# A change to a kernel

A Trainium2 kernel in Tile for eight cores. Each change is traced through the code before it is run; then its result is given, and at the end why.

## The inputs

From the reference program:

~~~python
D_MODEL = 1024
BATCH = 1
SEQ = 2048
DEPTH = 1
D_SSM = D_MODEL
SSM_HEAD_DIM = 64
SSM_HEADS = D_SSM // SSM_HEAD_DIM
SSM_GROUPS = 2
SSM_STATE = 128
CONV_WIDTH = 5
CHUNK = 128
D_XBC = D_SSM + 2 * SSM_GROUPS * SSM_STATE
ATTN_HEAD_DIM = 64
ATTN_HEADS = D_MODEL // ATTN_HEAD_DIM
ATTN_KV_HEADS = 4
D_ATTN = ATTN_HEADS * ATTN_HEAD_DIM
D_KV = ATTN_KV_HEADS * ATTN_HEAD_DIM
WINDOW = 128
BLOCK = 128
D_MIX = D_SSM + D_ATTN
D_FF = 4 * D_MODEL
EPS = 1e-6
IN_SIZES = (D_SSM, D_XBC, 2 * SSM_HEADS, D_ATTN, D_KV, D_KV)
D_IN = sum(IN_SIZES)
IN_OFFSETS = tuple(int(o) for o in np.cumsum(IN_SIZES)[:-1])
kernel_name = "hybrid_ssd_swa_encoder_layer"
_drawn_inputs = setup_float32
def setup_float32(seed: int = 0) -> dict:
    key = jax.random.key(0)
    ks = jax.random.split(key, 18)
    f32 = jnp.float32
    nrm = lambda k, shape, scale: jax.random.normal(k, shape, f32) * scale
    gain = lambda k, shape: 1.0 + 0.05 * jax.random.normal(k, shape, f32)
    dt0 = jnp.exp(jax.random.uniform(ks[5], (DEPTH, 2, SSM_HEADS), f32,
                                     jnp.log(1e-3), jnp.log(1e-1)))
    dt_bias = dt0 + jnp.log(-jnp.expm1(-dt0))
    a_log = jnp.log(jax.random.uniform(ks[6], (DEPTH, 2, SSM_HEADS), f32, 1.0, 16.0))
    return {
        "x": nrm(ks[0], (BATCH, SEQ, D_MODEL), 1.0),
        "norm_mix_pre": gain(ks[1], (DEPTH, D_MODEL)),
        "w_in": nrm(ks[2], (DEPTH, D_MODEL, D_IN), D_MODEL ** -0.5),
        "conv_w": nrm(ks[3], (DEPTH, CONV_WIDTH, D_XBC), CONV_WIDTH ** -0.5),
        "conv_b": nrm(ks[4], (DEPTH, D_XBC), 0.01),
        "dt_bias": dt_bias,
        "a_log": a_log,
        "d_skip": gain(ks[7], (DEPTH, SSM_HEADS)),
        "ssm_norm": gain(ks[8], (DEPTH, D_SSM)),
        "attn_sink": nrm(ks[9], (DEPTH, ATTN_HEADS), 0.5),
        "w_out": nrm(ks[10], (DEPTH, D_MIX, D_MODEL), D_MIX ** -0.5),
        "norm_mix_post": gain(ks[11], (DEPTH, D_MODEL)),
        "norm_mlp_pre": gain(ks[12], (DEPTH, D_MODEL)),
        "w_up": nrm(ks[13], (DEPTH, D_MODEL, D_FF), D_MODEL ** -0.5),
        "w_down": nrm(ks[14], (DEPTH, D_FF, D_MODEL), D_FF ** -0.5),
        "norm_mlp_post": gain(ks[15], (DEPTH, D_MODEL)),
    }
def setup_float32(seed=0):
    import zlib
    import numpy as np
    out = dict(_drawn_inputs(seed))
    spreads = {}
    factors = {'conv_b': 4.877, 'd_skip': 3.48, 'attn_sink': 8.0}
    for name, (base, spread) in spreads.items():
        noise = np.random.default_rng([zlib.crc32(name.encode()), seed]).standard_normal(out[name].shape)
        drawn = base * np.exp(spread * noise) if base else spread * noise
        out[name] = __import__('jax').numpy.asarray(drawn.astype(out[name].dtype))
    for name, factor in factors.items():
        out[name] = (out[name] * factor).astype(out[name].dtype)
    return out
def setup_inputs():
    return {k: jnp.asarray(v).astype(jnp.bfloat16) for k, v in setup_float32(0).items()}
~~~

## The kernel

This version passes the check below.

~~~python
import numpy as np
import ml_dtypes
import concourse.bass as bass
import concourse.tile as tile
from concourse import mybir
AF = mybir.ActivationFunctionType
OP = mybir.AluOpType
BF = mybir.dt.bfloat16
FH = mybir.dt.float16
F32 = mybir.dt.float32
EPS = 1e-6
D = 1024
NH = 16
def input_shard_spec():
    return {}
def _consts():
    i = np.arange(128)
    le = (i[:, None] <= i[None, :]).astype(np.float64)
    ge = (i[:, None] >= i[None, :]).astype(np.float64)
    lt = (i[:, None] < i[None, :]).astype(np.float64)
    gt = (i[:, None] > i[None, :]).astype(np.float64)
    cb = np.eye(128).astype(ml_dtypes.bfloat16)
    ch = np.concatenate([gt, lt, le, ge, np.ones((128, 128))], 1).astype(np.float16)
    q = i[:, None]
    k = np.arange(384)[None, :]
    dist = np.abs(k - 128 - q)
    pc = np.zeros((8, 128, 2, 384), np.float32)
    fl = np.ones((8, 128, 20), np.float32)
    for r in range(8):
        for c in range(2):
            key = (2 * r + c) * 128 + k - 128
            ok = (dist <= 128) & (key >= 0) & (key < 2048)
            pc[r, :, c] = np.where(ok, -dist, -(2.0 ** 30))
    for h in range(NH):
        slope = 2.0 ** (-8.0 * (h + 1) / NH)
        fl[:, (h % 2) * 64:(h % 2) * 64 + 64, 4 + h // 2] = 0.125 / slope
    fl[:, :, 12:] = -0.5
    fl[0, :, 0] = 0.0
    fl[7, :, 3] = 0.0
    return cb, ch, pc.astype(ml_dtypes.bfloat16), fl
def kernel(tc, ins, outs):
    nc = tc.nc
    V, S, G, T = nc.vector, nc.scalar, nc.gpsimd, nc.tensor
    cbn, chn, pcn, fln = _consts()
    cb_d = nc.inline_tensor(cbn, "c_bf")
    ch_d = nc.inline_tensor(chn, "c_fh")
    pc_d = nc.inline_tensor(pcn, "c_dist")
    fl_d = nc.inline_tensor(fln, "c_flag")
    from contextlib import ExitStack
    st = ExitStack()
    wp = st.enter_context(tc.tile_pool(name="w", bufs=6))
    cp = st.enter_context(tc.tile_pool(name="const", bufs=1))
    ps = st.enter_context(tc.psum_pool(name="ps", bufs=8))
    NB = {"pj": 2, "at": 3, "sd": 3}
    def psum(tag, shape, dt=F32, name="ps"):
        return ps.tile(shape, dt, name=name, tag=tag, bufs=NB[tag])
    def flat(ap):
        return ap.rearrange("p a b -> p (a b)")
    p_small = st.enter_context(tc.tile_pool(name="small", bufs=4))
    p1c = ExitStack()
    p1 = p1c.enter_context(tc.tile_pool(name="p1", bufs=1))
    p1r = p1c.enter_context(tc.tile_pool(name="p1r", bufs=2))
    wi, wo, wu, wd = ins["w_in"][0], ins["w_out"][0], ins["w_up"][0], ins["w_down"][0]
    def w_load(src, n, name):
        k = src.shape[0] // 128
        t = wp.tile([128, k, n], BF, name=name, tag="w")
        nc.sync.dma_start(out=t[:], in_=src.rearrange("(c p) n -> p c n", p=128))
        return t
    hT = p1.tile([128, 8, 512], BF, name="hT")
    pid = nc.sync.partition_id()
    x = ins["x"]
    def k2tile(shape, name, dt=BF):
        return p1.tile(shape, dt, name=name, tag="k2", bufs=9)
    xt = [cp.tile([128, D], BF, name=f"x{j}") if j in (1, 2) else k2tile([128, D], f"x{j}") for j in range(4)]
    offs = [(pid * 256 + 1920) % 2048, pid * 256, pid * 256 + 128, (pid * 256 + 256) % 2048]
    vec = cp.tile([84, 128], BF, name="vec")
    nc.scalar.dma_start(out=vec[0:8, :], in_=ins["norm_mix_pre"][0].rearrange("(c p) -> c p", p=128))
    cb = cp.tile([128, 128], BF, name="cb")
    nc.scalar.dma_start(out=cb[:], in_=cb_d[:, :])
    nc.scalar.dma_start(out=vec[8:68, :], in_=ins["conv_w"][0].rearrange("t (c p) -> (t c) p", p=128))
    nc.scalar.dma_start(out=vec[68:76, :], in_=ins["ssm_norm"][0].rearrange("(c p) -> c p", p=128))
    nc.scalar.dma_start(out=vec[76:84, :], in_=ins["norm_mlp_pre"][0].rearrange("(c p) -> c p", p=128))
    for j in (1, 2):
        nc.sync.dma_start(out=xt[j][:], in_=x[0, bass.ds(offs[j], 128), :])
    flag = cp.tile([128, 20], F32, name="flag")
    nc.sync.dma_start(out=flag[:], in_=fl_d[bass.ds(pid, 1)].rearrange("a p n -> p (a n)"))
    for j in (0, 3):
        nc.sync.dma_start(out=xt[j][:], in_=x[0, bass.ds(offs[j], 128), :])
    ident = cb[:, 0:128]
    nhalf = flag[:, 12:20]
    w_dt = cp.tile([128, 8, 32], BF, name="w_dt")
    nc.sync.dma_start(out=w_dt[:], in_=wi[:, 2560:2592].rearrange("(c p) n -> p c n", p=128))
    def bc_load(name, ap, n, dt=BF):
        t = cp.tile([128, n], dt, name=name)
        nc.scalar.dma_start(out=t[:], in_=ap.partition_broadcast(128))
        return t
    dtb = bc_load("dtb", ins["dt_bias"][0].rearrange("a h -> (a h)"), 32)
    alg = bc_load("alg", ins["a_log"][0].rearrange("a h -> (a h)"), 32)
    w_q = [w_load(wi[:, 2592 + 512 * i:3104 + 512 * i], 512, f"w_q{i}") for i in range(2)]
    ch = cp.tile([128, 640], FH, name="ch")
    nc.scalar.dma_start(out=ch[:], in_=ch_d[:, :])
    gt_h, lt_h, le_h, ge_h, ones_h = (ch[:, 128 * i:128 * i + 128] for i in range(5))
    w_kv = w_load(wi[:, 3616:4128], 512, "w_kv")
    dist = cp.tile([128, 2, 384], BF, name="dist")
    nc.sync.dma_start(out=dist[:], in_=pc_d[bass.ds(pid, 1)].rearrange("a p c n -> p (a c) n"))
    snk = bc_load("snk", ins["attn_sink"][0], NH)
    w_bc = w_load(wi[:, 2048:2560], 512, "w_bc")
    cbr = p1.tile([12, 128], BF, name="cbr")
    nc.scalar.dma_start(out=cbr[:], in_=ins["conv_b"][0].rearrange("(c p) -> c p", p=128))
    V.tensor_scalar(cbr[:], cbr[:], 0.5, None, op0=OP.mult)
    dsk = bc_load("dsk", ins["d_skip"][0], NH)
    w_xs = [w_load(wi[:, 1024 + 512 * i:1536 + 512 * i], 512, f"w_xs{i}") for i in range(2)]
    w_z = [w_load(wi[:, 512 * i:512 * i + 512], 512, f"w_z{i}") for i in range(2)]
    wpost = cp.tile([128, D], BF, name="wpost")
    nc.sync.dma_start(out=wpost[:], in_=ins["norm_mix_post"][0].partition_broadcast(128))
    w_o = [w_load(wo[512 * i:512 * i + 512, :], D, f"w_o{i}") for i in (2, 3, 0, 1)]
    vps = psum("sd", [128, 84], BF, "vps")
    T.transpose(vps[:], vec[:], ident[0:84, 0:84])
    vecT = cp.tile([128, 84], F32, name="vecT")
    V.tensor_copy(vecT[:], vps[:])
    nmix, nssm, nmlp = vecT[:, 0:8], vecT[:, 68:76], vecT[:, 76:84]
    cwh = cp.tile([128, 60], F32, name="cwh")
    V.tensor_scalar(cwh[:], vecT[:, 8:68], 0.5, None, op0=OP.mult)
    def rstd_of(ss, name, scale=1.0 / D, eps=EPS, n=1):
        v = p_small.tile([128, n], F32, name=name + "v", tag="rs_v")
        V.tensor_scalar(v[:], ss, scale, eps, op0=OP.mult, op1=OP.add)
        r = p_small.tile([128, n], F32, name=name + "r", tag="rs_r")
        G.tensor_tensor(r[:], v[:], nhalf[:, 0:n], op=OP.pow)
        return r
    hts = [k2tile([128, D], f"h{j}") for j in range(4)]
    for pair in ((1, 2), (0, 3)):
        for j in pair:
            ss = p_small.tile([128, 1], F32, name=f"ss{j}", tag="ss")
            junk = p1r.tile([128, D], BF, name=f"junk{j}", tag="r2", bufs=3)
            if j in (1, 0):
                S.activation(junk[:], xt[j][:], AF.Square, accum_out=ss[:])
            else:
                V.scalar_tensor_tensor(junk[:], xt[j][:], 1.0, xt[j][:], op0=OP.mult, op1=OP.mult, accum_out=ss[:])
            r = rstd_of(ss[:], f"rx{j}")
            if j in (0, 3):
                V.tensor_scalar(hts[j][:], xt[j][:], r[:], flag[:, j:j + 1], op0=OP.mult, op1=OP.mult)
            else:
                V.tensor_scalar(hts[j][:], xt[j][:], r[:], None, op0=OP.mult)
        for cc_ in range(2):
            tp_ = psum("at", [128, 4, 2, 128], BF, f"hps{pair[0]}{cc_}")
            for c4 in range(4):
                c = 4 * cc_ + c4
                for n, j in enumerate(pair):
                    T.transpose(tp_[:, c4, n, :], hts[j][:, 128 * c:128 * c + 128], ident)
                if pair[0] == 1:
                    dst, src = hT[:, c, 128:384], flat(tp_[:, c4])
                else:
                    dst, src = hT[:, c, :].rearrange("p (a b) -> p a b", b=128)[:, 0::3, :], tp_[:, c4]
                if c % 2 == 0:
                    V.tensor_scalar(dst, src, nmix[:, c:c + 1], None, op0=OP.mult)
                else:
                    S.activation(dst, src, AF.Copy, scale=nmix[:, c:c + 1])
    dps = psum("sd", [128, 2, 32], F32, "dps")
    for t in range(2):
        for c in range(8):
            T.matmul(dps[:, t, :], hT[:, c, 128 + 128 * t:256 + 128 * t], w_dt[:, c, :], start=c == 0, stop=c == 7)
    qT = p1.tile([128, 8, 256], BF, name="qT")
    for i in range(8):
        pp = psum("pj", [128, 256], F32, f"qps{i}")
        for c in range(8):
            T.matmul(pp[:], w_q[i // 4][:, c, 128 * (i % 4):128 * (i % 4) + 128], hT[:, c, 128:384], start=c == 0, stop=c == 7)
        S.activation(qT[:, i, :], pp[:], AF.Copy, scale=flag[:, 4 + i:5 + i])
    kT = p1.tile([128, 4, 512], BF, name="kT")
    for gp in range(2):
        pp = psum("pj", [128, 512], F32, f"kps{gp}")
        for c in range(8):
            T.matmul(pp[:], w_kv[:, c, 128 * gp:128 * gp + 128], hT[:, c, :], start=c == 0, stop=c == 7)
        V.tensor_copy(kT[0:64, 2 * gp, :], pp[0:64, :])
        V.tensor_copy(kT[64:128, 2 * gp + 1, :], pp[64:128, :])
        G.dma_start(out=kT[64:128, 2 * gp, :], in_=kT[0:64, 2 * gp, :])
        G.dma_start(out=kT[0:64, 2 * gp + 1, :], in_=kT[64:128, 2 * gp + 1, :])
    vt = p1.tile([128, 4, 4, 65], BF, name="vt")
    V.memset(vt[:, :, :, 64:65], 1.0)
    for j in range(4):
        pp = psum("pj", [128, 4, 64], F32, f"vps{j}")
        for c in range(8):
            T.matmul(flat(pp[:]), hT[:, c, 128 * j:128 * j + 128], w_kv[:, c, 256:512], start=c == 0, stop=c == 7)
        S.copy(vt[:, j, :, 0:64], pp[:])
    u = p1.tile([128, 2, 32], F32, name="u")
    V.tensor_tensor(u[:], dps[:], dtb[:].unsqueeze(1).to_broadcast([128, 2, 32]), op=OP.add)
    au = p1.tile([128, 2, 32], F32, name="au")
    S.activation(au[:], u[:], AF.Abs)
    S.activation(au[:], au[:], AF.Exp, scale=-1.0)
    S.activation(au[:], au[:], AF.Ln, bias=1.0)
    dt = p1.tile([128, 2, 32], F32, name="dt")
    V.scalar_tensor_tensor(dt[:], u[:], 0.0, au[:], op0=OP.max, op1=OP.add)
    aexp = p1.tile([128, 32], F32, name="aexp")
    S.activation(aexp[:], alg[:], AF.Exp)
    dA0 = p1.tile([128, 2, 32], F32, name="dA0")
    V.scalar_tensor_tensor(dA0[:], dt[:], -1.0, aexp[:].unsqueeze(1).to_broadcast([128, 2, 32]), op0=OP.mult, op1=OP.mult)
    dA = p1.tile([128, 2, 32], FH, name="dA")
    V.tensor_scalar(dA[:], dA0[:], -60000.0, None, op0=OP.max)
    dAf = p1.tile([128, 2, 32], F32, name="dAf")
    V.tensor_copy(dAf[:], dA[:])
    nsnk = p1.tile([128, NH], F32, name="nsnk")
    V.tensor_scalar(nsnk[:], snk[:], -1.0, None, op0=OP.mult)
    dec = p1.tile([128, 2, 96], F32, name="dec")
    for c in range(2):
        eps_ = psum("sd", [128, 96], F32, f"eps{c}")
        T.matmul(eps_[:, 0:16], le_h, dA[:, c, 0:16], start=True, stop=True)
        T.matmul(eps_[:, 16:32], ge_h, dA[:, c, 16:32], start=True, stop=True)
        T.matmul(eps_[:, 32:48], gt_h, dA[:, c, 0:16], start=True, stop=True)
        T.matmul(eps_[:, 48:64], lt_h, dA[:, c, 16:32], start=True, stop=True)
        T.matmul(eps_[:, 64:96], ones_h, dA[:, c, :], start=True, stop=True)
        S.activation(dec[:, c, :], eps_[:], AF.Exp)
    wfb = p1.tile([128, 2, 32], F32, name="wfb")
    V.tensor_tensor(wfb[:], dec[:, :, 32:64], dt[:], op=OP.mult)
    mixT = cp.tile([128, 16, 256], BF, name="mixT")
    bcn = p1.tile([128, 4, 256], BF, name="bcn")
    xs = p1.tile([128, 8, 256], BF, name="xs")
    def attention(c, gs):
        for g in gs:
            nm = p1r.tile([128, 4], F32, name=f"nm{c}{g}", tag="nm")
            P = p1r.tile([128, 4, 384], BF, name=f"P{c}{g}", tag="P", bufs=2)
            for j in range(4):
                h = 4 * g + j
                hs = slice(64 * (h % 2), 64 * (h % 2) + 64)
                slope = 2.0 ** (-8.0 * (h + 1) / NH)
                sp = psum("at", [128, 384], F32, f"sp{c}{h}")
                T.matmul(sp[:], qT[hs, h // 2, 128 * c:128 * c + 128], kT[hs, g, 128 * c:128 * c + 384], start=True, stop=True)
                sb = p1r.tile([128, 384], F32, name=f"sb{c}{h}", tag="sb", bufs=2)
                V.tensor_tensor_reduce(sb[:], sp[:], dist[:, c, :], -slope, nsnk[:, h:h + 1], OP.add, OP.min, nm[:, j:j + 1])
                S.activation(P[:, j, :], sb[:], AF.Exp, bias=nm[:, j:j + 1], scale=-1.0)
            es = p1r.tile([128, 4], F32, name=f"es{c}{g}", tag="es")
            G.tensor_tensor(es[:], nm[:], snk[:, 4 * g:4 * g + 4], op=OP.add)
            S.activation(es[:], es[:], AF.Exp)
            PT = p1r.tile([128, 4, 3, 128], BF, name=f"PT{c}{g}", tag="PT", bufs=2)
            for jj in range(2):
                tp_ = psum("at", [128, 2, 3, 128], BF, f"ptp{c}{g}{jj}")
                for j in range(2):
                    for kb in range(3):
                        T.transpose(tp_[:, j, kb, :], P[:, 2 * jj + j, 128 * kb:128 * kb + 128], ident)
                o, i_ = PT[:, 2 * jj:2 * jj + 2].rearrange("p a b c -> p (a b c)"), tp_[:].rearrange("p a b c -> p (a b c)")
                if jj == 0:
                    V.tensor_copy(o, i_)
                else:
                    S.copy(o, i_)
            op_ = psum("at", [128, 4, 65], F32, f"op{c}{g}")
            for j in range(4):
                for kb in range(3):
                    T.matmul(op_[:, j, :], PT[:, j, kb, :], vt[:, c + kb, g, :], start=kb == 0, stop=kb == 2)
            den = p1r.tile([128, 4], F32, name=f"den{c}{g}", tag="den")
            V.tensor_tensor(den[:], es[:], op_[:, :, 64], op=OP.add)
            V.reciprocal(den[:], den[:])
            ya = p1r.tile([128, 256], BF, name=f"ya{c}{g}", tag="ya")
            V.tensor_tensor(ya[:].rearrange("p (j d) -> p j d", j=4), op_[:, :, 0:64],
                            den[:].unsqueeze(2).to_broadcast([128, 4, 64]), op=OP.mult)
            yp = psum("at", [128, 2, 128], BF, f"yap{c}{g}")
            for ct in range(2):
                T.transpose(yp[:, ct, :], ya[:, 128 * ct:128 * ct + 128], ident)
            S.copy(mixT[:, 8 + 2 * g:10 + 2 * g, 128 * c:128 * c + 128], yp[:])
    diags = {}
    def diag_of(ct):
        dg = p1.tile([128, 5, 128], BF, name=f"diag{ct}", tag="diag", bufs=4)
        for tp in range(5):
            sc = cwh[:, tp * 12 + ct:tp * 12 + ct + 1]
            if tp % 2 == 1:
                V.tensor_scalar(dg[:, tp, :], ident, sc, None, op0=OP.mult)
            else:
                G.tensor_scalar(dg[:, tp, :], ident, sc, 1.0, op0=OP.mult, op1=OP.mult)
        return dg
    def xbc(ct):
        if ct >= 8:
            w, o = w_bc, (ct - 8) * 128
        else:
            w, o = w_xs[ct // 4], (ct % 4) * 128
        dg = diag_of(ct)
        pp = psum("pj", [128, 260], F32, f"xbc{ct}")
        for c in range(8):
            T.matmul(pp[:], w[:, c, o:o + 128], hT[:, c, 126:386], start=c == 0, stop=c == 7)
        xb = p1r.tile([128, 260], BF, name=f"xb{ct}", tag="xb", bufs=3)
        if ct % 2 == 0:
            V.tensor_copy(xb[:], pp[:])
        else:
            S.copy(xb[:], pp[:])
        cps = psum("sd", [128, 256], F32, f"cps{ct}")
        for tp in range(5):
            T.matmul(cps[:], dg[:, tp, :], xb[:, tp:tp + 256], start=tp == 0, stop=False)
        T.matmul(cps[:], cbr[:], ident[0:12, ct:ct + 1].to_broadcast([12, 256]), start=False, stop=True)
        th = p1r.tile([128, 256], BF, name=f"th{ct}", tag="th", bufs=2)
        S.activation(th[:], cps[:], AF.Tanh)
        dst = bcn[:, ct - 8, :] if ct >= 8 else xs[:, ct, :]
        V.scalar_tensor_tensor(dst, th[:], 1.0, cps[:], op0=OP.add, op1=OP.mult)
    attention(0, range(4))
    for ct in (8, 9, 10, 11, 0, 1, 2, 3, 4, 5, 6, 7):
        xbc(ct)
    XF, XB, XSK, CBm = [], [], [], []
    snd = p1.tile([128, 8, 264], BF, name="snd", tag="snd")
    s0 = p1.tile([128, 2, 1024], BF, name="s0")
    Bt, XW, X = [], [], []
    for c in range(2):
        sl = slice(128 * c, 128 * c + 128)
        btp = psum("sd", [128, 256], BF, f"btp{c}")
        for g in range(2):
            T.transpose(btp[:, 128 * g:128 * g + 128], bcn[:, g, sl], ident)
        bt = p1.tile([128, 256], BF, name=f"bt{c}")
        V.tensor_copy(bt[:], btp[:])
        Bt.append(bt)
        cbp = psum("sd", [128, 2, 128], F32, f"cbp{c}")
        for g in range(2):
            T.matmul(cbp[:, g, :], bcn[:, g, sl], bcn[:, 2 + g, sl], start=True, stop=True)
        cbm = p1.tile([128, 2, 2, 128], BF, name=f"cbm{c}")
        V.tensor_tensor(cbm[:, 0], cbp[:], le_h.unsqueeze(1).to_broadcast([128, 2, 128]), op=OP.mult)
        V.tensor_tensor(cbm[:, 1], cbp[:], ge_h.unsqueeze(1).to_broadcast([128, 2, 128]), op=OP.mult)
        CBm.append(cbm)
    def xmul(eng, c, coef, nm):
        t = k2tile([128, NH, 64], f"{nm}{c}")
        eng.tensor_tensor(t[:], X[c][:], coef.unsqueeze(2).to_broadcast([128, NH, 64]), op=OP.mult)
        return t
    for c in range(2):
        sl = slice(128 * c, 128 * c + 128)
        xp = psum("sd", [128, 1024], BF, f"xp{c}")
        for ct in range(8):
            T.transpose(xp[:, 128 * ct:128 * ct + 128], xs[:, ct, sl], ident)
        t = k2tile([128, NH, 64], f"X{c}")
        S.copy(t[:].rearrange("p h d -> p (h d)"), xp[:])
        X.append(t)
        XW.append((xmul(V, c, wfb[:, c, 0:16], "xwf"), xmul(G, c, wfb[:, c, 16:32], "xwb")))
    for c in range(2):
        XF.append(xmul(G, c, dt[:, c, 0:16], "xf"))
        XB.append(xmul(G, c, dt[:, c, 16:32], "xb_"))
        XSK.append(xmul(G, c, dsk[:], "xsk"))
    sndv = snd[:, :, 0:256].rearrange("p r (d f) -> p r d f", d=2)
    for d in range(2):
        first, second = (0, 1) if d == 0 else (1, 0)
        for g in range(2):
            fa = psum("sd", [128, 8, 64], F32, f"sa{d}{g}")
            T.matmul(flat(fa[:]), Bt[first][:, 128 * g:128 * g + 128], flat(XW[first][d][:, 8 * g:8 * g + 8, :]), start=True, stop=True)
            fb = psum("sd", [128, 8, 64], F32, f"sb{d}{g}")
            T.matmul(flat(fb[:]), Bt[second][:, 128 * g:128 * g + 128], flat(XW[second][d][:, 8 * g:8 * g + 8, :]), start=True, stop=True)
            S.copy(s0[:, d, 512 * g:512 * g + 512], flat(fa[:]))
            tm = p1r.tile([128, 8, 64], F32, name=f"stm{d}{g}", tag="yt0", bufs=1)
            V.tensor_tensor(tm[:], fa[:],
                            dec[:, second, 64 + 16 * d + 8 * g:64 + 16 * d + 8 * g + 8].unsqueeze(2).to_broadcast([128, 8, 64]),
                            op=OP.mult)
            V.tensor_tensor(sndv[:, 4 * g:4 * g + 4, d, :], tm[:].rearrange("p (r a) b -> p r (a b)", a=2),
                            fb[:].rearrange("p (r a) b -> p r (a b)", a=2), op=OP.add)
    dprod = p1.tile([128, 2, 16], F32, name="dprod")
    V.tensor_tensor(flat(dprod[:]), dec[:, 0, 64:96], dec[:, 1, 64:96], op=OP.mult)
    dpv = dprod[:].rearrange("p d (r a) -> p r d a", a=2)
    dhi = snd[:, :, 256:260].rearrange("p r (d a) -> p r d a", d=2)
    V.tensor_copy(dhi, dpv)
    V.tensor_tensor(snd[:, :, 260:264].rearrange("p r (d a) -> p r d a", d=2), dpv, dhi, op=OP.subtract)
    rcv = p1.tile([128, 8, 264], BF, name="rcv")
    grp = [list(range(8))]
    with tc.collective(replica_groups=grp, shared_outs=[rcv[:]], sems=1) as cc:
        (sem,) = cc.sems
        cc.remote_dma_broadcast_einops(rcv[:], snd[:], remote_sem=sem, rearrange="R p S f -> S p R f")
        cc.wait_inc(sem, 16, acquire=[rcv[:]])
    ret = p1.tile([128, 8, 2, 2, 64], BF, name="ret", tag="snd")
    V.memset(ret[:, 0, 0], 0.0)
    V.memset(ret[:, 7, 1], 0.0)
    rv = rcv[:, :, 0:256].rearrange("p r (d a f) -> p r d a f", d=2, a=2)
    rdt = p1.tile([128, 8, 4], F32, name="rdt")
    V.tensor_tensor(rdt[:], rcv[:, :, 256:260], rcv[:, :, 260:264], op=OP.add)
    rd = rdt[:].rearrange("p r (d a) -> p r d a", d=2)
    prev = [None, None]
    for i in range(7):
        cur = p1r.tile([128, 2, 2, 64], F32, name=f"pf{i}", tag="pf", bufs=2)
        for d in range(2):
            r = i if d == 0 else 7 - i
            for a in range(2):
                if i == 0:
                    V.tensor_copy(cur[:, d, a], rv[:, r, d, a])
                else:
                    V.scalar_tensor_tensor(cur[:, d, a], prev[:, d, a], rd[:, r, d, a:a + 1], rv[:, r, d, a],
                                           op0=OP.mult, op1=OP.add)
        prev = cur
        G.tensor_copy(ret[:, i + 1, 0], cur[:, 0])
        G.tensor_copy(ret[:, 6 - i, 1], cur[:, 1])
    rcv2 = p1.tile([128, 8, 256], BF, name="rcv2")
    with tc.collective(replica_groups=grp, shared_outs=[rcv2[:]], sems=1) as cc:
        (sem,) = cc.sems
        cc.remote_dma_broadcast_einops(rcv2[:], ret[:].rearrange("p r d a f -> p r (d a f)"), remote_sem=sem,
                                       rearrange="R p S f -> S p R f")
        cc.wait_inc(sem, 16, acquire=[rcv2[:]])
    pv = rcv2[:].rearrange("p r (d f) -> p r d f", d=2)
    prevs = [[None, None], [None, None]]
    for d in range(2):
        first, second = (0, 1) if d == 0 else (1, 0)
        prevs[d][first] = pv[:, :, d, :]
        pn = p1.tile([128, 8, 128], BF, name=f"pn{d}")
        for g in range(2):
            t = p1.tile([128, 4, 2, 64], F32, name=f"pt{d}{g}", tag="pt")
            V.tensor_tensor(t[:], pv[:, 4 * g:4 * g + 4, d, :].rearrange("p r (a f) -> p r a f", a=2),
                            dec[:, first, 64 + 16 * d + 8 * g:72 + 16 * d + 8 * g].rearrange("p (r a) -> p r a", a=2).unsqueeze(3).to_broadcast([128, 4, 2, 64]),
                            op=OP.mult)
            V.tensor_tensor(flat(pn[:, 4 * g:4 * g + 4, :]), t[:].rearrange("p a b c -> p (a b c)"),
                            s0[:, d, 512 * g:512 * g + 512], op=OP.add)
        prevs[d][second] = pn[:]
    zg = [p1.tile([128, D], BF, name=f"zg{t}") for t in range(2)]
    def gate(t):
        for i in range(2):
            pp = psum("pj", [128, 512], F32, f"zps{t}{i}")
            for c in range(8):
                T.matmul(pp[:], hT[:, c, 128 + 128 * t:256 + 128 * t], w_z[i][:, c, :], start=c == 0, stop=c == 7)
            th = p1r.tile([128, 512], BF, name=f"zth{t}{i}", tag="zth", bufs=1)
            S.activation(th[:], pp[:], AF.Tanh, scale=0.5)
            V.scalar_tensor_tensor(zg[t][:, 512 * i:512 * i + 512], th[:], 1.0, pp[:], op0=OP.add, op1=OP.mult)
    def ssd_out(c):
        sl = slice(128 * c, 128 * c + 128)
        yzt = p1r.tile([128, NH, 64], BF, name=f"yz{c}", tag="r2", bufs=3)
        for g in range(2):
            hh = slice(8 * g, 8 * g + 8)
            yp = psum("sd", [128, 8, 64], F32, f"yp{c}{g}")
            T.matmul(flat(yp[:]), ident, flat(XSK[c][:, hh, :]), start=True, stop=False)
            for q in range(2):
                h0 = 8 * g + 4 * q
                rf = p1r.tile([128, 4, 128], FH, name=f"rf{c}{h0}", tag="rf", bufs=2)
                rb = p1r.tile([128, 4, 128], FH, name=f"rb{c}{h0}", tag="rb", bufs=2)
                for j in range(4):
                    sf, sb_ = dAf[:, c, h0 + j:h0 + j + 1], dAf[:, c, 16 + h0 + j:17 + h0 + j]
                    if j == 0:
                        V.tensor_scalar(rf[:, j, :], le_h, sf, None, op0=OP.mult)
                    else:
                        G.tensor_scalar(rf[:, j, :], le_h, sf, 1.0, op0=OP.mult, op1=OP.mult)
                    G.tensor_scalar(rb[:, j, :], ge_h, sb_, 1.0, op0=OP.mult, op1=OP.mult)
                ep = psum("sd", [128, 4, 128], F32, f"ep{c}{h0}")
                T.matmul(flat(ep[:]), gt_h, flat(rf[:]), start=True, stop=False)
                T.matmul(flat(ep[:]), lt_h, flat(rb[:]), start=False, stop=True)
                L = p1r.tile([128, 4, 128], BF, name=f"L{c}{h0}", tag="L", bufs=2)
                S.activation(L[:], ep[:], AF.Exp)
                Mf = p1r.tile([128, 4, 128], BF, name=f"Mf{c}{h0}", tag="Mf", bufs=2)
                Mb = p1r.tile([128, 4, 128], BF, name=f"Mb{c}{h0}", tag="Mb", bufs=2)
                V.tensor_tensor(Mf[:], L[:], CBm[c][:, 0, g, :].unsqueeze(1).to_broadcast([128, 4, 128]), op=OP.mult)
                V.tensor_tensor(Mb[:], L[:], CBm[c][:, 1, g, :].unsqueeze(1).to_broadcast([128, 4, 128]), op=OP.mult)
                for j in range(4):
                    h = h0 + j
                    T.matmul(yp[:, 4 * q + j, :], Mf[:, j, :], XF[c][:, h, :], start=False, stop=False)
                    T.matmul(yp[:, 4 * q + j, :], Mb[:, j, :], XB[c][:, h, :], start=False, stop=(q == 1 and j == 3))
            ts = []
            for d in range(2):
                op_ = psum("pj", [128, 8, 64], F32, f"yo{c}{g}{d}")
                T.matmul(flat(op_[:]), bcn[:, 2 + g, sl], prevs[d][c][:, 4 * g:4 * g + 4, :], start=True, stop=True)
                ef = dec[:, c, 16 * d + 8 * g:16 * d + 8 * g + 8].unsqueeze(2).to_broadcast([128, 8, 64])
                t = p1r.tile([128, 8, 64], BF if d else F32, name=f"yt{c}{g}{d}", tag=f"yt{d}", bufs=1)
                if d == 0:
                    V.tensor_tensor(t[:], op_[:], ef, op=OP.mult)
                else:
                    tc_ = p1r.tile([128, 8, 64], BF, name=f"yc{c}{g}", tag="yc", bufs=1)
                    S.copy(tc_[:], op_[:])
                    G.tensor_tensor(t[:], tc_[:], ef, op=OP.mult)
                ts.append(t)
            V.tensor_tensor(ts[0][:], ts[0][:], yp[:], op=OP.add)
            yb = p1r.tile([128, 8, 64], BF, name=f"yb{c}{g}", tag="yb", bufs=1)
            G.tensor_tensor(yb[:], ts[1][:], ts[0][:], op=OP.add)
            V.tensor_tensor(yzt[:, hh, :], yb[:], zg[c][:].rearrange("p (h d) -> p h d", d=64)[:, hh, :], op=OP.mult)
        ss = p_small.tile([128, 1], F32, name=f"yss{c}", tag="ss")
        junk = p1r.tile([128, D], BF, name=f"yjunk{c}", tag="r2", bufs=3)
        S.activation(junk[:], flat(yzt[:]), AF.Square, accum_out=ss[:])
        r = rstd_of(ss[:], f"ry{c}", scale=1.0 / D, eps=4 * EPS)
        yn = p1r.tile([128, D], BF, name=f"yn{c}", tag="r2", bufs=3)
        V.tensor_scalar(yn[:], flat(yzt[:]), r[:], None, op0=OP.mult)
        yp2 = psum("sd", [128, 8, 128], BF, f"ysp{c}")
        for ct in range(8):
            T.transpose(yp2[:, ct, :], yn[:, 128 * ct:128 * ct + 128], ident)
        V.tensor_tensor(mixT[:, 0:8, sl], yp2[:], nssm.unsqueeze(2).to_broadcast([128, 8, 128]), op=OP.mult)
    x1 = [cp.tile([128, D], F32, name=f"x1_{t}") for t in range(2)]
    h2T = cp.tile([128, 8, 256], BF, name="h2T")
    def post(t, halves, wb, resid, out_t, nm, nbuf=2):
        ss2 = p_small.tile([128, 2], F32, name=f"{nm}ss{t}", tag="ss2")
        pws = []
        for i in range(2):
            jk = cp.tile([128, 512], BF, name=f"{nm}jk{t}{i}", tag="h2")
            S.activation(jk[:], halves[i][:], AF.Square, accum_out=ss2[:, i:i + 1])
            pw = cp.tile([128, 512], F32, name=f"{nm}pw{t}{i}", tag="pw", bufs=2)
            V.tensor_tensor(pw[:], halves[i][:], wb[:, 512 * i:512 * i + 512], op=OP.mult)
            pws.append(pw)
        ss = p_small.tile([128, 1], F32, name=f"{nm}s{t}", tag="ss")
        V.tensor_tensor(ss[:], ss2[:, 0:1], ss2[:, 1:2], op=OP.add)
        r = rstd_of(ss[:], f"{nm}r{t}")
        for i in range(2):
            s = slice(512 * i, 512 * i + 512)
            V.scalar_tensor_tensor(out_t[:, s], pws[i][:], r[:], resid[:, s], op0=OP.mult, op1=OP.add)
    def mix_out(t):
        tk = slice(128 * t, 128 * t + 128)
        halves = []
        for i in range(2):
            pp = psum("pj", [128, 512], F32, f"mx{t}{i}")
            for n, k in enumerate([8, 9, 10, 11, 12, 13, 14, 15, 0, 1, 2, 3, 4, 5, 6, 7]):
                T.matmul(pp[:], mixT[:, k, tk], w_o[n // 4][:, n % 4, 512 * i:512 * i + 512], start=n == 0, stop=n == 15)
            halves.append(pp)
        post(t, halves, wpost, xt[1 + t], x1[t], "mx")
        ss2 = p_small.tile([128, 2], F32, name=f"h2ss{t}", tag="ss2")
        for i in range(2):
            jk = cp.tile([128, 512], BF, name=f"h2jk{t}{i}", tag="h2")
            S.activation(jk[:], x1[t][:, 512 * i:512 * i + 512], AF.Square, accum_out=ss2[:, i:i + 1])
        ss = p_small.tile([128, 1], F32, name=f"h2s{t}", tag="ss")
        V.tensor_tensor(ss[:], ss2[:, 0:1], ss2[:, 1:2], op=OP.add)
        r = rstd_of(ss[:], f"h2r{t}")
        h2 = cp.tile([128, D], BF, name=f"h2_{t}", tag="h2")
        V.tensor_scalar(h2[:, 0:512], x1[t][:, 0:512], r[:], None, op0=OP.mult)
        S.activation(h2[:, 512:1024], x1[t][:, 512:1024], AF.Copy, scale=r[:])
        for i in range(2):
            hp = psum("sd", [128, 4, 128], BF, f"h2p{t}{i}")
            for ct in range(4):
                T.transpose(hp[:, ct, :], h2[:, 512 * i + 128 * ct:512 * i + 128 * ct + 128], ident)
            if i == 0:
                V.tensor_tensor(h2T[:, 0:4, tk], hp[:], nmlp[:, 0:4].unsqueeze(2).to_broadcast([128, 4, 128]), op=OP.mult)
            else:
                for ct in range(4):
                    S.activation(h2T[:, 4 + ct, tk], hp[:, ct, :], AF.Copy, scale=nmlp[:, 4 + ct:5 + ct])
    gate(0)
    gate(1)
    ssd_out(0)
    mix_out(0)
    attention(1, range(4))
    ssd_out(1)
    mix_out(1)
    p1c.close()
    p2 = st.enter_context(tc.tile_pool(name="p2", bufs=1, reuse_waits="tile"))
    fT = p2.tile([128, 32, 256], BF, name="fT")
    w_u = [w_load(wu[:, 512 * i:512 * i + 512], 512, f"w_u{i}") for i in range(8)]
    w_d = []
    for i in range(8):
        t = p2.tile([128, 4, D], BF, name=f"w_d{i}")
        nc.sync.dma_start(out=t[:], in_=wd[512 * i:512 * i + 512, :].rearrange("(c p) n -> p c n", p=128))
        w_d.append(t)
    wmlp = p2.tile([128, D], BF, name="wmlp")
    nc.sync.dma_start(out=wmlp[:], in_=ins["norm_mlp_post"][0].partition_broadcast(128))
    def up(f, tk, n):
        pp = psum(("pj", "at")[f % 2], [128, 2, n], F32, f"up{f}_{tk.start}")
        for a in range(2):
            ff = 2 * f + a
            for c in range(8):
                T.matmul(pp[:, a, :], w_u[ff // 4][:, c, 128 * (ff % 4):128 * (ff % 4) + 128], h2T[:, c, tk], start=c == 0, stop=c == 7)
        rl = p2.tile([128, 2, n], F32, name=f"rl{f}_{tk.start}", tag="rl", bufs=3)
        S.activation(rl[:], pp[:], AF.Relu)
        V.tensor_tensor(fT[:, 2 * f:2 * f + 2, tk], rl[:], pp[:], op=OP.mult)
    NS = 6
    for tk in (slice(0, 128), slice(128, 256)):
        for f in range(NS):
            up(f, tk, 128)
    for f in range(NS, 16):
        up(f, slice(0, 256), 256)
    for t in range(2):
        tk = slice(128 * t, 128 * t + 128)
        halves = []
        for i in range(2):
            pp = psum("pj" if t == 0 else "at", [128, 512], F32, f"dn{t}{i}")
            for k in range(32):
                T.matmul(pp[:], fT[:, k, tk], w_d[k // 4][:, k % 4, 512 * i:512 * i + 512], start=k == 0, stop=k == 31)
            halves.append(pp)
        yo = p2.tile([128, D], BF, name=f"yo{t}", tag="yo")
        post(t, halves, wmlp, x1[t], yo, "dn")
        every = p2.tile([128, 8, D], BF, name=f"every{t}")
        with tc.collective(replica_groups=grp, shared_outs=[every[:]], sems=1) as cc:
            (sem,) = cc.sems
            cc.remote_dma_broadcast_einops(every[:], yo[:], remote_sem=sem, repeat="R p f -> S p R f")
            cc.wait_inc(sem, 16, acquire=[every[:]])
        dst = outs[0][0].rearrange("(r t p) f -> t p r f", r=8, t=2)
        nc.sync.dma_start(out=dst[t], in_=every[:])
    st.close()
~~~

## The check

Each version is built for the chip and then run in the instruction-level simulator with its race detector on. The run must end, and the outputs must be finite and agree with the reference within bounds. A version can fail by a data race, a semaphore race, a deadlock, NaN or inf, wrong values, a read of memory that it has not written, or a refusal by the build. The simulator fills memory that was never written with NaN and refuses most reads of bytes that still belong to an earlier tile. Tile gives a tile its slot at its first write; tiles of one tag take their slots in the order in which the code first writes them, while other ready work may be reordered; a deadlock over slots is found when the kernel is built.

## Change 1, to the kernel above

~~~diff
--- before.py
+++ after.py
@@ -51,7 +51,7 @@
     wp = st.enter_context(tc.tile_pool(name="w", bufs=6))
     cp = st.enter_context(tc.tile_pool(name="const", bufs=1))
     ps = st.enter_context(tc.psum_pool(name="ps", bufs=8))
-    NB = {"pj": 2, "at": 3, "sd": 3}
+    NB = {"pj": 2, "s": 2, "pt": 2, "sd": 2}
     def psum(tag, shape, dt=F32, name="ps"):
         return ps.tile(shape, dt, name=name, tag=tag, bufs=NB[tag])
     def flat(ap):
@@ -71,48 +71,48 @@
     x = ins["x"]
     def k2tile(shape, name, dt=BF):
         return p1.tile(shape, dt, name=name, tag="k2", bufs=9)
-    xt = [cp.tile([128, D], BF, name=f"x{j}") if j in (1, 2) else k2tile([128, D], f"x{j}") for j in range(4)]
+    xt = [k2tile([128, D], f"x{j}") for j in range(4)]
     offs = [(pid * 256 + 1920) % 2048, pid * 256, pid * 256 + 128, (pid * 256 + 256) % 2048]
     vec = cp.tile([84, 128], BF, name="vec")
     nc.scalar.dma_start(out=vec[0:8, :], in_=ins["norm_mix_pre"][0].rearrange("(c p) -> c p", p=128))
     cb = cp.tile([128, 128], BF, name="cb")
     nc.scalar.dma_start(out=cb[:], in_=cb_d[:, :])
     nc.scalar.dma_start(out=vec[8:68, :], in_=ins["conv_w"][0].rearrange("t (c p) -> (t c) p", p=128))
-    nc.scalar.dma_start(out=vec[68:76, :], in_=ins["ssm_norm"][0].rearrange("(c p) -> c p", p=128))
-    nc.scalar.dma_start(out=vec[76:84, :], in_=ins["norm_mlp_pre"][0].rearrange("(c p) -> c p", p=128))
     for j in (1, 2):
         nc.sync.dma_start(out=xt[j][:], in_=x[0, bass.ds(offs[j], 128), :])
     flag = cp.tile([128, 20], F32, name="flag")
     nc.sync.dma_start(out=flag[:], in_=fl_d[bass.ds(pid, 1)].rearrange("a p n -> p (a n)"))
+    w_q = [w_load(wi[:, 2592:3104], 512, "w_q0")]
     for j in (0, 3):
         nc.sync.dma_start(out=xt[j][:], in_=x[0, bass.ds(offs[j], 128), :])
     ident = cb[:, 0:128]
     nhalf = flag[:, 12:20]
+    nc.scalar.dma_start(out=vec[68:76, :], in_=ins["ssm_norm"][0].rearrange("(c p) -> c p", p=128))
+    nc.scalar.dma_start(out=vec[76:84, :], in_=ins["norm_mlp_pre"][0].rearrange("(c p) -> c p", p=128))
+    def bc_load(name, ap, n, dt=BF):
+        t = cp.tile([128, n], dt, name=name)
+        nc.sync.dma_start(out=t[:], in_=ap.partition_broadcast(128))
+        return t
+    w_q.append(w_load(wi[:, 3104:3616], 512, "w_q1"))
+    w_kv = w_load(wi[:, 3616:4128], 512, "w_kv")
     w_dt = cp.tile([128, 8, 32], BF, name="w_dt")
     nc.sync.dma_start(out=w_dt[:], in_=wi[:, 2560:2592].rearrange("(c p) n -> p c n", p=128))
-    def bc_load(name, ap, n, dt=BF):
-        t = cp.tile([128, n], dt, name=name)
-        nc.scalar.dma_start(out=t[:], in_=ap.partition_broadcast(128))
-        return t
     dtb = bc_load("dtb", ins["dt_bias"][0].rearrange("a h -> (a h)"), 32)
     alg = bc_load("alg", ins["a_log"][0].rearrange("a h -> (a h)"), 32)
-    w_q = [w_load(wi[:, 2592 + 512 * i:3104 + 512 * i], 512, f"w_q{i}") for i in range(2)]
     ch = cp.tile([128, 640], FH, name="ch")
-    nc.scalar.dma_start(out=ch[:], in_=ch_d[:, :])
+    nc.sync.dma_start(out=ch[:], in_=ch_d[:, :])
     gt_h, lt_h, le_h, ge_h, ones_h = (ch[:, 128 * i:128 * i + 128] for i in range(5))
-    w_kv = w_load(wi[:, 3616:4128], 512, "w_kv")
     dist = cp.tile([128, 2, 384], BF, name="dist")
     nc.sync.dma_start(out=dist[:], in_=pc_d[bass.ds(pid, 1)].rearrange("a p c n -> p (a c) n"))
     snk = bc_load("snk", ins["attn_sink"][0], NH)
     w_bc = w_load(wi[:, 2048:2560], 512, "w_bc")
-    cbr = p1.tile([12, 128], BF, name="cbr")
-    nc.scalar.dma_start(out=cbr[:], in_=ins["conv_b"][0].rearrange("(c p) -> c p", p=128))
-    V.tensor_scalar(cbr[:], cbr[:], 0.5, None, op0=OP.mult)
-    dsk = bc_load("dsk", ins["d_skip"][0], NH)
+    cbr = cp.tile([12, 128], BF, name="cbr")
+    nc.sync.dma_start(out=cbr[:], in_=ins["conv_b"][0].rearrange("(c p) -> c p", p=128))
+    dskb = cp.tile([128, 8], BF, name="dskb")
+    for a in range(2):
+        nc.sync.dma_start(out=dskb[64 * a:64 * a + 64, :], in_=ins["d_skip"][0].rearrange("(c a) -> a c", a=2)[a].partition_broadcast(64))
     w_xs = [w_load(wi[:, 1024 + 512 * i:1536 + 512 * i], 512, f"w_xs{i}") for i in range(2)]
     w_z = [w_load(wi[:, 512 * i:512 * i + 512], 512, f"w_z{i}") for i in range(2)]
-    wpost = cp.tile([128, D], BF, name="wpost")
-    nc.sync.dma_start(out=wpost[:], in_=ins["norm_mix_post"][0].partition_broadcast(128))
     w_o = [w_load(wo[512 * i:512 * i + 512, :], D, f"w_o{i}") for i in (2, 3, 0, 1)]
     vps = psum("sd", [128, 84], BF, "vps")
     T.transpose(vps[:], vec[:], ident[0:84, 0:84])
@@ -142,7 +142,7 @@
             else:
                 V.tensor_scalar(hts[j][:], xt[j][:], r[:], None, op0=OP.mult)
         for cc_ in range(2):
-            tp_ = psum("at", [128, 4, 2, 128], BF, f"hps{pair[0]}{cc_}")
+            tp_ = psum("s" if cc_ else "pt", [128, 4, 2, 128], BF, f"hps{pair[0]}{cc_}")
             for c4 in range(4):
                 c = 4 * cc_ + c4
                 for n, j in enumerate(pair):
@@ -221,26 +221,26 @@
                 h = 4 * g + j
                 hs = slice(64 * (h % 2), 64 * (h % 2) + 64)
                 slope = 2.0 ** (-8.0 * (h + 1) / NH)
-                sp = psum("at", [128, 384], F32, f"sp{c}{h}")
+                sp = psum("s", [128, 384], F32, f"sp{c}{h}")
                 T.matmul(sp[:], qT[hs, h // 2, 128 * c:128 * c + 128], kT[hs, g, 128 * c:128 * c + 384], start=True, stop=True)
                 sb = p1r.tile([128, 384], F32, name=f"sb{c}{h}", tag="sb", bufs=2)
                 V.tensor_tensor_reduce(sb[:], sp[:], dist[:, c, :], -slope, nsnk[:, h:h + 1], OP.add, OP.min, nm[:, j:j + 1])
                 S.activation(P[:, j, :], sb[:], AF.Exp, bias=nm[:, j:j + 1], scale=-1.0)
             es = p1r.tile([128, 4], F32, name=f"es{c}{g}", tag="es")
-            G.tensor_tensor(es[:], nm[:], snk[:, 4 * g:4 * g + 4], op=OP.add)
+            V.tensor_tensor(es[:], nm[:], snk[:, 4 * g:4 * g + 4], op=OP.add)
             S.activation(es[:], es[:], AF.Exp)
             PT = p1r.tile([128, 4, 3, 128], BF, name=f"PT{c}{g}", tag="PT", bufs=2)
             for jj in range(2):
-                tp_ = psum("at", [128, 2, 3, 128], BF, f"ptp{c}{g}{jj}")
+                tp_ = psum("pt", [128, 2, 3, 128], BF, f"ptp{c}{g}{jj}")
                 for j in range(2):
                     for kb in range(3):
                         T.transpose(tp_[:, j, kb, :], P[:, 2 * jj + j, 128 * kb:128 * kb + 128], ident)
                 o, i_ = PT[:, 2 * jj:2 * jj + 2].rearrange("p a b c -> p (a b c)"), tp_[:].rearrange("p a b c -> p (a b c)")
-                if jj == 0:
+                if jj == 0 and g % 2 == 0:
                     V.tensor_copy(o, i_)
                 else:
                     S.copy(o, i_)
-            op_ = psum("at", [128, 4, 65], F32, f"op{c}{g}")
+            op_ = psum("pt", [128, 4, 65], F32, f"op{c}{g}")
             for j in range(4):
                 for kb in range(3):
                     T.matmul(op_[:, j, :], PT[:, j, kb, :], vt[:, c + kb, g, :], start=kb == 0, stop=kb == 2)
@@ -250,7 +250,7 @@
             ya = p1r.tile([128, 256], BF, name=f"ya{c}{g}", tag="ya")
             V.tensor_tensor(ya[:].rearrange("p (j d) -> p j d", j=4), op_[:, :, 0:64],
                             den[:].unsqueeze(2).to_broadcast([128, 4, 64]), op=OP.mult)
-            yp = psum("at", [128, 2, 128], BF, f"yap{c}{g}")
+            yp = psum("pt", [128, 2, 128], BF, f"yap{c}{g}")
             for ct in range(2):
                 T.transpose(yp[:, ct, :], ya[:, 128 * ct:128 * ct + 128], ident)
             S.copy(mixT[:, 8 + 2 * g:10 + 2 * g, 128 * c:128 * c + 128], yp[:])
@@ -286,10 +286,34 @@
         S.activation(th[:], cps[:], AF.Tanh)
         dst = bcn[:, ct - 8, :] if ct >= 8 else xs[:, ct, :]
         V.scalar_tensor_tensor(dst, th[:], 1.0, cps[:], op0=OP.add, op1=OP.mult)
+    L = p1.tile([128, 2, 16, 128], BF, name="L")
+    def decay_mats(c):
+        for h0 in range(0, 16, 4):
+            rf = p1r.tile([128, 4, 128], FH, name=f"rf{c}{h0}", tag="rf", bufs=2)
+            rb = p1r.tile([128, 4, 128], FH, name=f"rb{c}{h0}", tag="rb", bufs=2)
+            for j in range(4):
+                sf, sb_ = dAf[:, c, h0 + j:h0 + j + 1], dAf[:, c, 16 + h0 + j:17 + h0 + j]
+                if j == 0:
+                    V.tensor_scalar(rf[:, j, :], le_h, sf, None, op0=OP.mult)
+                else:
+                    G.tensor_scalar(rf[:, j, :], le_h, sf, 1.0, op0=OP.mult, op1=OP.mult)
+                G.tensor_scalar(rb[:, j, :], ge_h, sb_, 1.0, op0=OP.mult, op1=OP.mult)
+            ep = psum("sd", [128, 4, 128], F32, f"ep{c}{h0}")
+            T.matmul(flat(ep[:]), gt_h, flat(rf[:]), start=True, stop=False)
+            T.matmul(flat(ep[:]), lt_h, flat(rb[:]), start=False, stop=True)
+            S.activation(L[:, c, h0:h0 + 4, :], ep[:], AF.Exp)
     attention(0, range(4))
+    decay_mats(0)
+    V.tensor_scalar(cbr[:], cbr[:], 0.5, None, op0=OP.mult)
     for ct in (8, 9, 10, 11, 0, 1, 2, 3, 4, 5, 6, 7):
         xbc(ct)
-    XF, XB, XSK, CBm = [], [], [], []
+    decay_mats(1)
+    dskf = p1.tile([128, 8], F32, name="dskf")
+    V.tensor_copy(dskf[:], dskb[:])
+    dskd = p1.tile([128, 8, 128], BF, name="dskd")
+    for ct in range(8):
+        G.tensor_scalar(dskd[:, ct, :], ident, dskf[:, ct:ct + 1], 1.0, op0=OP.mult, op1=OP.mult)
+    XF, XB, CBm = [], [], []
     snd = p1.tile([128, 8, 264], BF, name="snd", tag="snd")
     s0 = p1.tile([128, 2, 1024], BF, name="s0")
     Bt, XW, X = [], [], []
@@ -324,7 +348,6 @@
     for c in range(2):
         XF.append(xmul(G, c, dt[:, c, 0:16], "xf"))
         XB.append(xmul(G, c, dt[:, c, 16:32], "xb_"))
-        XSK.append(xmul(G, c, dsk[:], "xsk"))
     sndv = snd[:, :, 0:256].rearrange("p r (d f) -> p r d f", d=2)
     for d in range(2):
         first, second = (0, 1) if d == 0 else (1, 0)
@@ -408,34 +431,21 @@
         for g in range(2):
             hh = slice(8 * g, 8 * g + 8)
             yp = psum("sd", [128, 8, 64], F32, f"yp{c}{g}")
-            T.matmul(flat(yp[:]), ident, flat(XSK[c][:, hh, :]), start=True, stop=False)
             for q in range(2):
                 h0 = 8 * g + 4 * q
-                rf = p1r.tile([128, 4, 128], FH, name=f"rf{c}{h0}", tag="rf", bufs=2)
-                rb = p1r.tile([128, 4, 128], FH, name=f"rb{c}{h0}", tag="rb", bufs=2)
-                for j in range(4):
-                    sf, sb_ = dAf[:, c, h0 + j:h0 + j + 1], dAf[:, c, 16 + h0 + j:17 + h0 + j]
-                    if j == 0:
-                        V.tensor_scalar(rf[:, j, :], le_h, sf, None, op0=OP.mult)
-                    else:
-                        G.tensor_scalar(rf[:, j, :], le_h, sf, 1.0, op0=OP.mult, op1=OP.mult)
-                    G.tensor_scalar(rb[:, j, :], ge_h, sb_, 1.0, op0=OP.mult, op1=OP.mult)
-                ep = psum("sd", [128, 4, 128], F32, f"ep{c}{h0}")
-                T.matmul(flat(ep[:]), gt_h, flat(rf[:]), start=True, stop=False)
-                T.matmul(flat(ep[:]), lt_h, flat(rb[:]), start=False, stop=True)
-                L = p1r.tile([128, 4, 128], BF, name=f"L{c}{h0}", tag="L", bufs=2)
-                S.activation(L[:], ep[:], AF.Exp)
                 Mf = p1r.tile([128, 4, 128], BF, name=f"Mf{c}{h0}", tag="Mf", bufs=2)
                 Mb = p1r.tile([128, 4, 128], BF, name=f"Mb{c}{h0}", tag="Mb", bufs=2)
-                V.tensor_tensor(Mf[:], L[:], CBm[c][:, 0, g, :].unsqueeze(1).to_broadcast([128, 4, 128]), op=OP.mult)
-                V.tensor_tensor(Mb[:], L[:], CBm[c][:, 1, g, :].unsqueeze(1).to_broadcast([128, 4, 128]), op=OP.mult)
+                for d, M in ((0, Mf), (1, Mb)):
+                    V.tensor_tensor(M[:], L[:, c, h0:h0 + 4, :], CBm[c][:, d, g, :].unsqueeze(1).to_broadcast([128, 4, 128]), op=OP.mult)
                 for j in range(4):
                     h = h0 + j
+                    if j % 2 == 0:
+                        T.matmul(flat(yp[:, 4 * q + j:4 * q + j + 2, :]), xs[:, h // 2, sl], dskd[:, h // 2, :], start=True, stop=False)
                     T.matmul(yp[:, 4 * q + j, :], Mf[:, j, :], XF[c][:, h, :], start=False, stop=False)
-                    T.matmul(yp[:, 4 * q + j, :], Mb[:, j, :], XB[c][:, h, :], start=False, stop=(q == 1 and j == 3))
+                    T.matmul(yp[:, 4 * q + j, :], Mb[:, j, :], XB[c][:, h, :], start=False, stop=j % 2 == 1)
             ts = []
             for d in range(2):
-                op_ = psum("pj", [128, 8, 64], F32, f"yo{c}{g}{d}")
+                op_ = psum("s", [128, 8, 64], F32, f"yo{c}{g}{d}")
                 T.matmul(flat(op_[:]), bcn[:, 2 + g, sl], prevs[d][c][:, 4 * g:4 * g + 4, :], start=True, stop=True)
                 ef = dec[:, c, 16 * d + 8 * g:16 * d + 8 * g + 8].unsqueeze(2).to_broadcast([128, 8, 64])
                 t = p1r.tile([128, 8, 64], BF if d else F32, name=f"yt{c}{g}{d}", tag=f"yt{d}", bufs=1)
@@ -456,7 +466,7 @@
         r = rstd_of(ss[:], f"ry{c}", scale=1.0 / D, eps=4 * EPS)
         yn = p1r.tile([128, D], BF, name=f"yn{c}", tag="r2", bufs=3)
         V.tensor_scalar(yn[:], flat(yzt[:]), r[:], None, op0=OP.mult)
-        yp2 = psum("sd", [128, 8, 128], BF, f"ysp{c}")
+        yp2 = psum("pt", [128, 8, 128], BF, f"ysp{c}")
         for ct in range(8):
             T.transpose(yp2[:, ct, :], yn[:, 128 * ct:128 * ct + 128], ident)
         V.tensor_tensor(mixT[:, 0:8, sl], yp2[:], nssm.unsqueeze(2).to_broadcast([128, 8, 128]), op=OP.mult)
@@ -485,7 +495,7 @@
             for n, k in enumerate([8, 9, 10, 11, 12, 13, 14, 15, 0, 1, 2, 3, 4, 5, 6, 7]):
                 T.matmul(pp[:], mixT[:, k, tk], w_o[n // 4][:, n % 4, 512 * i:512 * i + 512], start=n == 0, stop=n == 15)
             halves.append(pp)
-        post(t, halves, wpost, xt[1 + t], x1[t], "mx")
+        post(t, halves, wpost, xres[1 + t], x1[t], "mx")
         ss2 = p_small.tile([128, 2], F32, name=f"h2ss{t}", tag="ss2")
         for i in range(2):
             jk = cp.tile([128, 512], BF, name=f"h2jk{t}{i}", tag="h2")
@@ -497,7 +507,7 @@
         V.tensor_scalar(h2[:, 0:512], x1[t][:, 0:512], r[:], None, op0=OP.mult)
         S.activation(h2[:, 512:1024], x1[t][:, 512:1024], AF.Copy, scale=r[:])
         for i in range(2):
-            hp = psum("sd", [128, 4, 128], BF, f"h2p{t}{i}")
+            hp = psum("pt", [128, 4, 128], BF, f"h2p{t}{i}")
             for ct in range(4):
                 T.transpose(hp[:, ct, :], h2[:, 512 * i + 128 * ct:512 * i + 128 * ct + 128], ident)
             if i == 0:
@@ -505,11 +515,16 @@
             else:
                 for ct in range(4):
                     S.activation(h2T[:, 4 + ct, tk], hp[:, ct, :], AF.Copy, scale=nmlp[:, 4 + ct:5 + ct])
+    wpost = k2tile([128, D], "wpost")
+    nc.sync.dma_start(out=wpost[:], in_=ins["norm_mix_post"][0].partition_broadcast(128))
+    xres = [None, k2tile([128, D], "xr1"), k2tile([128, D], "xr2")]
+    for j in (1, 2):
+        nc.sync.dma_start(out=xres[j][:], in_=x[0, bass.ds(offs[j], 128), :])
+    attention(1, range(4))
     gate(0)
     gate(1)
     ssd_out(0)
     mix_out(0)
-    attention(1, range(4))
     ssd_out(1)
     mix_out(1)
     p1c.close()
@@ -524,7 +539,7 @@
     wmlp = p2.tile([128, D], BF, name="wmlp")
     nc.sync.dma_start(out=wmlp[:], in_=ins["norm_mlp_post"][0].partition_broadcast(128))
     def up(f, tk, n):
-        pp = psum(("pj", "at")[f % 2], [128, 2, n], F32, f"up{f}_{tk.start}")
+        pp = psum(("sd", "s")[f % 2], [128, 2, n], F32, f"up{f}_{tk.start}")
         for a in range(2):
             ff = 2 * f + a
             for c in range(8):
@@ -542,7 +557,7 @@
         tk = slice(128 * t, 128 * t + 128)
         halves = []
         for i in range(2):
-            pp = psum("pj" if t == 0 else "at", [128, 512], F32, f"dn{t}{i}")
+            pp = psum("pj" if t == 0 else "pt", [128, 512], F32, f"dn{t}{i}")
             for k in range(32):
                 T.matmul(pp[:], fT[:, k, tk], w_d[k // 4][:, k % 4, 512 * i:512 * i + 512], start=k == 0, stop=k == 31)
             halves.append(pp)
~~~

### Trace

1. Hunks in order.
 - `NB`: PSUM tags become pj 2, s 2, pt 2, sd 2, total 8 banks.
 - `xt`: all four tiles go to tag "k2" (9 slots); two 2048-byte tiles leave `cp`.
 - Loads: `vec[68:84]` moves later; `bc_load`, `ch` and `cbr` go to sync; `cbr` moves from p1 to `cp`; `dsk` becomes `dskb`; `wpost` leaves `cp`.
 - Attention: tags s and pt; `es` add on Vector; one copy choice changes.
 - New p1 tile `L`, `decay_mats`, `dskf`, `dskd`; `XSK` and the rotating `L` go.
 - `ssd_out`: the skip term is a matmul with `dskd`, with `start=True` per head pair; `op_` in s, `yp2` in pt.
 - `mix_out`: `xres` replaces `xt`; `wpost` and `xr1`, `xr2` come from k2 with new DMAs; `attention(1)` comes before the gates.
 - MLP: PSUM tags only.

2. PSUM tags. Does any tag need three live tiles? In attention, pt gets ptp0, ptp1, op, yap. op needs ptp0's copy, which depends only on earlier `P`; yap needs ptp1's copy. In the state loop sd holds `fa` and `fb`, both released before the next pair. In `ssd_out` sd holds only `yp`, because `ep` has moved out. `yo` uses s twice, each read by its own `V` or `S` operation. `mx` and `dn` hold two halves, in pj or pt, with two slots each. No cycle appears.

3. k2 order. First writes: x1, x2, x0, x3, h1, h2, h0, h3 (eight), then X0 as the ninth. The x and h tiles die once hT is built. After them come X0, xwf0, xwb0, X1, xwf1, xwb1, xf0, xb_0, xf1: nine. The tenth, xb_1, needs a slot to come free: X0's last readers are xf0 and xb_0, already earlier. wpost can take X1's slot after xb_1; xr1 and xr2 can take xw slots after the state matmuls. The sync queue ahead of wpost holds w_o loads, which wait for w_q, w_kv, w_bc and w_xs readers, none of which needs wpost. The order is acyclic.

4. Weight slots. Six "w" slots: w_q0, w_q1, w_kv, w_bc, w_xs0, w_xs1 fill without waiting. w_z0 is the first to wait, on the q projection. Every small load that moved to sync (`dtb`, `alg`, `ch`, `snk`, `cbr`, `dskb`) is issued before that, so none is stuck behind a weight whose release depends on it.

5. Skip term. `dskb[64a:64a+64, c]` holds d_skip[2c+a], so partition p of column ct carries head 2ct + p//64. `dskd[:, ct, :]` is that diagonal. The product `xs[:, h // 2, sl]`ᵀ · `dskd` gives x[token, channel]·d[channel] over 128 columns, the two heads of the pair. Shapes and meaning agree. `dskf` is an F32 scalar operand in SBUF, legal for `G.tensor_scalar`.

6. Does the repeated `start=True` destroy a sum? yp is one whole bank. Pair 0 writes columns 0–127, adds Mf0, Mb0, Mf1, Mb1, and ends. Pair 1 then clears the bank's bits. The Trainium skill's PSUM page says the clear touches bits, not data. Columns 0–127 receive no further matmul, and matmuls complete in program order. A middle trip (q=1, j=0, columns 256–383) and the last (j=2, columns 384–511) are alike. The sums survive.

7. `cbr` is loaded, halved after `decay_mats(0)` and first read in `xbc(8)` afterwards. `vec` is full before the transpose reads it, by tracked dependency. `L[:, c]` is written for all 16 heads before `ssd_out(c)`. `xres[1 + t]` is written by DMA before `mix_out`. Every new name has a writer before its first reader.

8. Space. `L` is 2·16·128·2 = 8192 bytes and `dskd` 2048, against 2048 from the old `L` slots, 4096 from x1 and x2, and 2048 from wpost. Growth is about 2080 bytes with `dskf`, so the full sum is needed. In bytes per partition, padded to 32:
 - w: 6·8192 = 49152.
 - cp: vec 256, cb 256, flag 96, w_dt 512, dtb 64, alg 64, ch 1280, dist 1536, snk 32, cbr 256, dskb 32, vecT 352, cwh 256 = 4992; mixT 8192, x1_0 and x1_1 8192, h2T 4096, h2 2048, pw 4096. Total 31616.
 - small: four tags of four slots, 512.
 - p1: hT 8192, k2 18432, qT 4096, kT 4096, vt 2080 = 36896; u, au, dt, dA0 1024, dA 128, dAf 256, aexp 128, nsnk 64, dec 768, wfb 256 → 39520; bcn 2048, xs 4096, diag 5120 → 50784; L 8192, dskf 32, dskd 2048 → 61056; snd 4224, s0 4096, bt 1024, cbm 2048, dprod 128 → 72576; rcv 4224, rdt 128, rcv2 4096, pn 4096, pt 2048, zg 4096 → 91264.
 - p1r: r2 6144, P 6144, sb 3072, PT 6144, ya 1024, xb 1632, th 1024, yt0 2048, yt1 1024, pf 2048, zth 1024, rf and rb 4096, Mf and Mb 4096, yc 1024, yb 1024, nm/es/den 192. Total 41760.
 The sum is 49152 + 31616 + 512 + 91264 + 41760 = 214304.

9. Against which limit? The Trainium skill's SBUF page gives 224 KiB active less 16 KiB of descriptor scratch, about 208 KiB = 212992. The new total exceeds it by 1312 bytes. Without any padding the sum is 213640, still 648 over.

10. Cross-check on the passing code. cp gains x1, x2, wpost and dsk and loses dskb and cbr: 37504. p1 loses L, dskf and dskd and gains cbr: 81248. p1r gains the two L slots: 43808. The sum is 49152 + 37504 + 512 + 81248 + 43808 = 212224, which is 768 below 212992. The count therefore agrees with the version that passes, and growth of 2080 uses up more than the spare.

11. Do lifetimes relieve it? `p1c.close()` comes only after `mix_out(1)`, so p1, p1r, cp and w all stand together. p2 (fT 16384, w_d 65536, wmlp 2048, rl 6144, yo 2048, every 32768 = 124928) replaces p1 and p1r and is smaller; the peak is in the first phase.

12. Weighing. Arithmetic, order and PSUM tags hold; the one fault found is SBUF capacity, met when the pools are placed, before any run. The doubt is that the limit is stated as approximate and the excess is about 1.3 KiB. The forecast is a refusal by the build for lack of space. Should the space suffice, the riskiest access is the repeated `start=True` in yp, closed by the completed pair before each clear.

Verdict before the run: the build refuses it (chance of passing: 24 in 100).

### Result

The version was refused by the build.

~~~text
ValueError: Not enough space for pool "p1r" with 40.78125 kb per partition, max_allocated=0 in MemoryType.SB. There was 39.34375 kb per partition left
Pool allocated at kernel.py:74
~~~

## Trying a fix

Steps 8 and 9 found it: their 41760 bytes for `p1r` are the message's 40.78125 kb. The 39.34375 kb left are 40288 bytes, so 1472 are missing. The `diag` ring, four slots of 1280 bytes in `p1`, can give 2560 with two slots kept.

~~~diff
--- before.py
+++ after.py
@@ -257,5 +257,5 @@
     diags = {}
     def diag_of(ct):
-        dg = p1.tile([128, 5, 128], BF, name=f"diag{ct}", tag="diag", bufs=4)
+        dg = p1.tile([128, 5, 128], BF, name=f"diag{ct}", tag="diag", bufs=2)
         for tp in range(5):
             sc = cwh[:, tp * 12 + ct:tp * 12 + ct + 1]
~~~

The space left for `p1r` grows to 41.84375 kb, 1088 bytes above its need. `diag10` now waits for the five `cps8` matmuls, which need only `diag8`, `xb8` and an `sd` bank, so no wait cycle arises; later trips are alike. `p2` needs 124928 bytes against 130464 from `p1` and `p1r`, so it still fits. The remaining risk is a fault hidden behind the refusal, in the late k2 loads or the repeated `start=True`. Chance of passing: 85 in 100.

The patched version passed the check.

The run confirms that 2560 bytes from `diag` close the shortage of 1472; the patched version was not run on a chip. The patch cures the fault for the check, by a real saving. It gives up two of the four diagonal sets that could be held ahead, and keeps the whole change. Another place would be three `diag` slots with two `xb` slots, 1280 + 544 = 1824 bytes.

## Why change 1 failed

The rule comes from the message: every pool open at the same time has to fit in one partition, so growth in one pool can refuse another. Before the change the large decay tile did not exist: `L` rotated through two slots of 1024 bytes in "p1r", and the five pools summed to 212224, below the limit.

On a chip. The build refuses this version, so no program exists and nothing reaches a chip.

The trace in hindsight. The forecast was right, and by the right cause: step 8 decided it. Step 9 is false in two numbers: "exceeds it by 1312 bytes", where the message gives 1472, since the room matches 212832 rather than 212992 on the trace's other pool totals. Its "still 648 over" becomes 808, and step 12's "about 1.3 KiB" becomes 1.4375 KiB, for the same reason. Step 10's passing sum of 212224 recounts and still fits, with 608 bytes to spare in that room. The result settles step 12's doubt about the approximate limit. The patched version leaves unchanged the repeated `start=True`, the tag "k2" order and the PSUM tags, so its pass supports steps 2, 3 and 6.

To carry over. When a change adds or enlarges a tile, gives a tag more slots or turns a rotating tile into one that is kept, add up every simultaneously open pool in padded bytes, counting what was freed in the other pools too, because the pool that is refused need not be the one that grew.
